# A change to a kernel

A Trainium2 kernel in raw Bass. Each change is traced through the code before it is run; then its result is given, and at the end why.

## The inputs

From the reference program:

~~~python
D_MODEL = 1024
BATCH = 1
SEQ = 256
DEPTH = 2
CTX_LEN = 256
GRID_W = 64
EPS = 1e-6
BR_WIDTH = D_MODEL // 2
N_BRANCH = 3
DA_SUB = 64
DA_VDIM = 2 * DA_SUB
DA_HEADS = BR_WIDTH // DA_VDIM
DA_QK = DA_HEADS * 2 * DA_SUB
BLOCK_Q = 128
ROPE_BASE = 10000.0
ROPE_NF = DA_SUB // 4
HY_WIDTH = BR_WIDTH
HY_SHORT = 3
HY_BANDS = 16
HY_EMB = 1 + 2 * HY_BANDS
HY_HIDDEN = 64
HY_TARGET = 1e-2
HY_FAST_DECAY = 0.3
HY_SLOW_DECAY = 1.5
HY_MIN_DECAY = math.log(HY_TARGET) / HY_SLOW_DECAY
HY_MAX_DECAY = math.log(HY_TARGET) / HY_FAST_DECAY
GM_WIDTH = BR_WIDTH
GM_GROUPS = 8
GM_CHUNK = 128
COL_K = 0
COL_V = COL_K + DA_QK
COL_Q = COL_V + BR_WIDTH
COL_GA = COL_Q + DA_QK
COL_HY = COL_GA + BR_WIDTH
COL_GB = COL_HY + 3 * HY_WIDTH
COL_GM = COL_GB + BR_WIDTH
COL_GC = COL_GM + 2 * GM_WIDTH
COL_MG = COL_GC + BR_WIDTH
COL_END = COL_MG + N_BRANCH * D_MODEL
DEPTH_2 = 1
HEAD_DIM = 64
ROPE_DIM = HEAD_DIM // 4
ROPE_THETA = 500000.0
NORM_EPS = 1e-6
ATTN_SCALE = HEAD_DIM ** -0.5
def setup_inputs(seed=0):
    out = dict(first_inputs(seed))
    for name, value in second_inputs(seed + 1).items():
        if name != "x":
            out[name + "_2"] = value
    return out
def setup_inputs(seed=0):
    import zlib
    import numpy as np
    out = dict(_drawn_inputs(seed))
    spreads = {}
    factors = {'ada_b': 2.77,
     'da_lambda': 6.628,
     'da_subln': 5.5,
     'hy_short_b': 3.892,
     'gm_ln_g': 8.0,
     'gm_ln_b': 8.0,
     'gm_bs': 3.044,
     'nsa_q_gain_2': 6.534,
     'nsa_kc_gain_2': 8.0,
     'nsa_ks_gain_2': 8.0,
     'nsa_kw_gain_2': 8.0,
     'nsa_pe_k_2': 8.0,
     'nsa_pe_v_2': 3.997,
     'moba_q_gain_2': 6.482,
     'moba_k_gain_2': 7.4,
     'g_ple_2': 3.849}
    for name, (base, spread) in spreads.items():
        noise = np.random.default_rng([zlib.crc32(name.encode()), seed]).standard_normal(out[name].shape)
        drawn = base * np.exp(spread * noise) if base else spread * noise
        out[name] = __import__('jax').numpy.asarray(drawn.astype(out[name].dtype))
    for name, factor in factors.items():
        out[name] = (out[name] * factor).astype(out[name].dtype)
    return out
~~~

## The kernel

This version passes the check below. Parts that the changes do not touch are left out, as marked.

~~~python
import math
import numpy as np
import concourse.bass as bass
from concourse import mybir
F32 = mybir.dt.float32
F32R = mybir.dt.float32r
I32 = mybir.dt.int32
ACT = mybir.ActivationFunctionType
ALU = mybir.AluOpType
AXX = mybir.AxisListType.X
P = 128
D = 1024
KT = D // P
TOK = 256
# ... lines 15 to 20 left out
RAW = 4
SPLIT = 4
# ... lines 23 to 35 left out
FRONT = 4 * len(FRONT_ADA)
LANDINGS = 8
# ... lines 38 to 74 left out
        self.t, self.kind, self.l, self.j, self.n, self.use = t, kind, l, j, n, use
def plan():
    tiles, extra, uses = [], {}, 0
# ... lines 78 to 109 left out
        for kind in ("q", "k") if l else ("k", "q"):
# ... lines 111 to 176 left out
    for pair in range(4):
# ... lines 178 to 192 left out
class Kernel:
# ... lines 194 to 198 left out
    def __init__(self, nc, ins, out):
        self.nc, self.ins, self.out = nc, ins, out
        self.tiles, self.extra = plan()
        self.first = {}
        for T in self.tiles:
# ... lines 204 to 206 left out
        M, G = self.M, self.G
# ... lines 208 to 212 left out
    def mark(self, sem, *key):
        self.count[sem] = self.count.get(sem, 0) + 1
        if self.dry:
            assert key not in self.table, key
            self.table[key] = (sem, self.count[sem])
            return None, 1
        assert self.table[key] == (sem, self.count[sem]), key
        return self.sems[sem], 1
    def at(self, *key):
        if self.dry:
            return None, 0
        sem, value = self.table[key]
        return self.sems[sem], value
# ... lines 226 to 255 left out
    def memory(self):
        nc, sb = self.nc, self.sb
        self.G = [nc.alloc_psum_tensor(f"gemm_bank{i}", [P, 512], F32) for i in range(4)]
        self.M = [nc.alloc_psum_tensor(f"misc_bank{i}", [P, 512], F32) for i in range(4)]
        self.raw = sb("raw", [P, RAW, 1024])
        self.whi = sb("whi", [P, SPLIT, 1024], F32R)
        self.wlo = sb("wlo", [P, SPLIT, 1024], F32R)
        self.x = sb("x", [P, KT, ALL])
        at = nc.sbuf_base
# ... lines 265 to 267 left out
        at = nc.sbuf_base
        self.arena = sb("arena", [P, 24, ALL])
        self.arena_r = nc.alloc_sbuf_tensor_at("arena_r", [P, 24, ALL], F32R, offset=at)
        at = nc.sbuf_base
# ... lines 272 to 350 left out
    def hi(self, k, s):
        return self.halves[:, k, s * ALL:s * ALL + TOK]
    def lo(self, k, s):
        return self.halves[:, k, s * ALL + TOK:s * ALL + ALL]
# ... lines 355 to 358 left out
    def three(self, out, w_hi, w_lo, r_hi, r_lo, first, last):
        mm = self.pe.matmul
        mm(out, w_lo, r_hi, start=first, stop=False)
        mm(out, w_hi, r_lo, start=False, stop=False)
        return mm(out, w_hi, r_hi, start=False, stop=last)
    def pe_feature_joined(self, T, bank, hi, lo, begun=None):
# ... lines 365 to 372 left out
    def pe_bank(self, use):
        if use >= 4:
            self.pe.wait_ge(*self.at("evac", use - 4))
        return self.G[use % 4]
    def pe_part(self, T, part):
        s = T.t % SPLIT
        if part == 0:
            self.pe.wait_ge(*self.at("tile_lo", T.t))
# ... lines 381 to 384 left out
        if part == 2:
            m.then_inc(*self.mark("tile_used", "used", T.t))
    def pe_some(self, T, a, b):
        s = T.t % SPLIT
        if a == 0:
            self.pe.wait_ge(*self.at("tile_lo", T.t))
# ... lines 391 to 394 left out
        if b == KT:
            m.then_inc(*self.mark("tile_used", "used", T.t))
            self.pe_next += 1
    def pe_feature(self, T, bank, hi, lo, begun=None, col=0):
# ... lines 399 to 416 left out
    def pe_tile(self, T):
        pe, s = self.pe, T.t % SPLIT
        hi, lo = self.whi[:, s, :], self.wlo[:, s, :]
        lead = T.t == self.first[T.kind, T.l]
        kind, j = T.kind, T.j
        if kind == "ada":
            pe.wait_ge(*self.raw_landed(T.t))
        else:
            pe.wait_ge(*self.at("tile_lo", T.t))
# ... lines 426 to 438 left out
        elif kind == "bgate":
            if j >= 2:
                pe.wait_ge(*self.at("evac", T.use - 2))
            m = self.pe_feature(T, self.G[j % 2], hi, lo)
        elif kind in ("k", "q", "hy", "gu", "gate", "esel", "zc", "head", "wout", "wout2", "pgate"):
            begun = {"k": ("h", T.l), "wout": ("merged", T.l), "zc": ("hn", "g_mix"), "wout2": ("merged", 2), "pgate": ("hn", "g_ple")}.get(kind)
            if kind == "pgate" and j == 3:
                pe.wait_ge(*self.at("rstd", "g_ple"))
            m = self.pe_feature(T, self.pe_bank(T.use), hi, lo, begun if lead else None)
        elif kind in ("v", "gv", "vm", "vsg"):
            ntt, width = T.n // P, 280 if kind == "vsg" else 512
            order = [(i, kk) for i in range(ntt) for kk in range(2)] if j == 3 else [(i, kk) for kk in range(2) for i in range(ntt)]
            for i, kk in order:
                if j == 0 and kk == 0:
                    self.pe_bank(T.use + i)
                k, c = 2 * j + kk, slice(kk * 512, kk * 512 + width)
                if T.l:
                    tk = slice(i % 2 * P, (i % 2 + 1) * P)
                    h_hi, h_lo = self.hi(k, i // 2)[:, tk], self.lo(k, i // 2)[:, tk]
                else:
                    tk = slice(i * P, (i + 1) * P)
                    h_hi, h_lo = self.hhi[:, k, tk], self.hlo[:, k, tk]
                m = self.three(self.G[(T.use + i) % 4][:, 0:width], h_hi, h_lo, hi[:, c], lo[:, c], k == 0, k == KT - 1)
                if k == KT - 1 and i < ntt - 1:
                    m.then_inc(*self.mark("pe_rows", "row_done", T.t, i))
        elif kind == "term":
            br, pair = j
            for o in range(2):
                b = self.pe_bank(T.use + o)
                for k in range(BT):
                    if pair == 0 and o == 0:
                        pe.wait_ge(*self.at("gated", T.l, 4 * br + k))
                    c = slice((o * BT + k) * P, (o * BT + k + 1) * P)
                    m = self.three(b[:, 0:T.n], hi[:, c], lo[:, c], self.arena_r[:, 8 * br + k, 0:T.n], self.arena_r[:, 8 * br + 4 + k, 0:T.n], k == 0, k == BT - 1)
        elif kind == "sel":
            m = self.pe_feature(T, self.M[T.use % 4], hi, lo)
        elif kind == "cmp":
            which, g = j
            if g == 0:
                pe.wait_ge(*self.at("cmp_lo", which))
                self.pe_bank(T.use)
            b = self.G[T.use % 4]
            for q in range(4):
                jj, c = 4 * g + q, slice(q * 256, (q + 1) * 256)
                m = self.three(b[0:2 * NCMP, 0:256], self.cmp_xh[:, jj, :], self.cmp_xl[:, jj, :], hi[:, c], lo[:, c], jj == 0, jj == 15)
        elif kind == "up":
            pair, br = j
            if lead:
                pe.wait_ge(*self.at("evac", T.use - 1))
            for o in range(2):
                b = self.pe_bank(T.use + o)
                for k in range(BT):
                    if lead and o == 0:
                        pe.wait_ge(*self.at("att_lo", k))
                    c = slice((o * BT + k) * P, (o * BT + k + 1) * P)
                    m = self.three(b[:, 0:TOK], hi[:, c], lo[:, c], self.hi(br * BT + k, 1), self.lo(br * BT + k, 1), k == 0, k == BT - 1)
        elif kind == "ffg":
            m = self.pe_feature_joined(T, self.pe_ff_gate(T), hi, lo, ("hn", "g_ffn") if lead else None)
        elif kind == "ffu":
            m = self.pe_feature_joined(T, self.pe_bank(T.use), hi, lo)
        elif kind == "down":
            if j == 0:
                pe.wait_ge(*self.at("evac", self.tiles[T.t - 1].use))
            pe.wait_ge(*self.at("ffn_lo", j))
            for o in range(KT):
                c = slice(o * P, (o + 1) * P)
                pe.matmul(self.out_banks[o][:, :], hi[:, c], self.ah_al[:, j, :], start=(j == 0), stop=False)
                m = pe.matmul(self.out_banks[o][:, 0:TOK], lo[:, c], self.ah[:, j, :], start=False, stop=(j == FT - 1))
        elif kind == "pproj":
            if j == 0:
                pe.wait_ge(*self.at("ple_lo"))
            for o in range(4):
                if j == 0:
                    pe.wait_ge(*self.at("down_r", 4 + o))
                for k in range(2):
                    c = slice((o * 2 + k) * P, (o * 2 + k + 1) * P)
                    t = slice(k * TOK, (k + 1) * TOK)
                    m = self.three(self.M[o][:, j * TOK:(j + 1) * TOK], hi[:, c], lo[:, c], self.ph[:, t], self.pl[:, t], k == 0, k == 1)
        m.then_inc(*self.mark("tile_used", "used", T.t))
    def pe_turn(self, l, g):
# ... lines 519 to 527 left out
        else:
            b = self.pe_bank(self.extra["ada", l, g])
# ... lines 530 to 535 left out
    def ada_bank(self, T):
        return self.M[2] if (T.l, T.j[0]) in ASIDE else self.G[T.use % 4]
    def pe_ff_gate(self, T):
        if T.use >= 4:
            self.pe.wait_ge(*self.at("evac", T.use - 4))
        if T.j == 2:
            self.pe.wait_ge(*self.at("rstd", "g_ffn"))
        return self.M[T.use % 4]
    def pe_sum(self, stage, k, n, first=None, last=None):
        if stage in POOLED:
            if k == KT - 1:
                self.pe_pooled(stage, n)
            return
        first, last = k == 0 if first is None else first, k == KT - 1 if last is None else last
        self.pe.wait_ge(*self.at("sq", stage, k))
        self.pe.matmul(self.sum_bank.get(stage, self.M[0])[:, 0:n], self.c["mean_all"], self.tmp[:, k % 2, 0:n], start=first, stop=last).then_inc(*self.mark("pe_sum", "summed", stage, k))
    def pe_pooled(self, stage, n):
# ... lines 553 to 556 left out
        self.pe.matmul(bank, self.c["mean_all"], self.tmp[:, (KT - 1) % 2, 0:n], start=False, stop=True).then_inc(*self.mark("pe_sum", "summed", stage, KT - 1))
    def first_square(self, s, k):
        return self.arena[:, 12 + k, self.half(s)]
    def pe_first_sum(self, k):
        self.pe.wait_ge(*self.at("sq", "x0", 0, k))
        m = self.pe.matmul(self.M[0][:, self.half(0)], self.c["mean_all"], self.first_square(0, k), start=(k == 0), stop=(k == KT - 1))
        if k == KT - 1:
            m.then_inc(*self.mark("pe_sum", "summed", "x0", 0))
    def pe_first_pooled(self):
# ... lines 566 to 568 left out
        pe.matmul(self.M[0][:, self.half(1)], self.c["mean_all"], self.sq_sum[:, self.half(1)], start=True, stop=True).then_inc(*self.mark("pe_sum", "summed", "x0", 1))
# ... lines 570 to 597 left out
    def spec_bank(self, l, i):
        if l == 0:
            return self.M[i]
        return self.M[1 + i] if i < 3 else self.G[self.extra["spec", 1] % 4]
    def pe_spec(self, l):
# ... lines 603 to 606 left out
        for part in range(2):
            for par in range(2):
                if l and part and par:
                    self.pe_bank(self.extra["spec", 1])
# ... lines 611 to 624 left out
    def pe_quad(self):
        pe, n = self.pe, 0
        tiles = self.tiles[FRONT:FRONT + 4]
        for step, (i, k) in enumerate(QUAD):
            T = tiles[i]
            s, c = T.t % SPLIT, slice(k * P, (k + 1) * P)
            if k == 0:
                pe.wait_ge(*self.at("tile_lo", T.t))
                self.pe_bank(T.use)
# ... lines 634 to 636 left out
            m = self.three(self.G[T.use % 4][:, 0:T.n], self.whi[:, s, c], self.wlo[:, s, c], self.hhi[:, k, 0:T.n], self.hlo[:, k, 0:T.n], k == 0, k == KT - 1)
            if k == KT - 1:
                m.then_inc(*self.mark("tile_used", "used", T.t))
# ... lines 640 to 645 left out
        assert self.pe_next == FRONT
        self.pe_next += 4
    def rows(self, l, g):
        return self.front_rows if (l, g) in self.FRONT_GROUPS else self.late_rows
    def half(self, s):
        return slice(s * TOK, (s + 1) * TOK)
    def pe_cross_sum(self, s, k):
        self.pe.wait_ge(*self.at("sq", ("res", 0, s), k))
        self.pe.matmul(self.M[0][:, self.half(s)], self.c["mean_all"], self.tmp[:, k % 2, self.half(s)], start=(k == 0), stop=(k == KT - 1)).then_inc(*self.mark("pe_sum", "summed", ("res", 0, s), k))
    def pe_cross_queries(self, tiles, last_ada):
        n = 0
        for step, (i, k) in enumerate(QUAD):
            T = tiles[i]
            if k == 0:
                self.pe.wait_ge(*self.at("tile_lo", T.t))
                self.pe_bank(T.use)
# ... lines 662 to 665 left out
            if k == KT - 1:
                m.then_inc(*self.mark("tile_used", "used", T.t))
# ... lines 668 to 671 left out
    def pe_cross_keys(self, T, side, lead):
        if side == 0:
            self.pe.wait_ge(*self.at("tile_lo", T.t))
            self.pe_bank(T.use)
# ... lines 676 to 679 left out
        if side:
            m.then_inc(*self.mark("tile_used", "used", T.t))
    def pe_cross_step(self, T, k, side):
        w, s = slice(k * P, (k + 1) * P), T.t % SPLIT
        return self.three(self.G[T.use % 4][:, self.half(side)], self.whi[:, s, w], self.wlo[:, s, w], self.hi(k, side), self.lo(k, side), k == 0, k == KT - 1)
    def pe_cross(self):
        queries, moving, keys = (self.tiles[self.pe_next + 4 * i:self.pe_next + 4 * i + 4] for i in range(3))
        for k in range(KT):
            self.pe_cross_sum(0, k)
        for T in moving[:3]:
# ... lines 690 to 694 left out
        self.pe_next += 12
# ... lines 696 to 707 left out
    def pe_scores(self, l, u):
        (q_off, k_off, nkeys), h, i = self.units(l)[u]
        pe, q = self.pe, slice(q_off + i * P, q_off + (i + 1) * P)
        if u:
            pe.wait_ge(*self.at("exp", l, u - 1, 1))
        for m in range(2):
            r = slice(m * 64, (m + 1) * 64)
            mm = pe.matmul(self.M[m][:, 0:nkeys], self.Q[r, h, q], self.K[r, h, k_off:k_off + nkeys], start=True, stop=True)
        mm.then_inc(*self.mark("pe_att", "scores", l, u))
    def pe_attention(self, l):
# ... lines 718 to 724 left out
        for u in range(n):
# ... lines 726 to 729 left out
            else:
                T = self.tiles[self.pe_next]
# ... lines 732 to 734 left out
            if l == 0 and u % 2:
                self.pe_next += 1
# ... lines 737 to 749 left out
            if i == 1:
                pe.wait_ge(*self.at("wt", l, u))
                if u == 1:
                    pe.wait_ge(*self.at("evac", self.tiles[self.first["v", l]].use + 3))
# ... lines 754 to 782 left out
    def pe_conv(self, l):
        pe, seqs = self.pe, 1 if l else 2
        hy, ut, freq = self.arena[:, 0:12, :], self.arena[:, 12:16, :], self.freq
# ... lines 786 to 789 left out
        for s in range(seqs):
            for t in range(2):
                b = self.M[(2 * s + t) % 4]
                for c in range(BT):
                    m = pe.transpose(b[:, c * P:(c + 1) * P], hy[:, 4 + c, s * TOK + t:(s + 1) * TOK:2], self.ident)
# ... lines 795 to 797 left out
        for s in range(seqs):
# ... lines 799 to 804 left out
            if s + 1 < seqs:
                self.pe_rows(self.tiles[self.pe_next], 0, 4)
            pe.wait_ge(*self.at("spec", l, s))
            for c in range(BT):
                b, ch = self.M[c], slice(c * P, (c + 1) * P)
# ... lines 810 to 813 left out
            if s + 1 < seqs:
                self.pe_rows(self.tiles[self.pe_next], 4, 8)
    def pe_rows(self, T, a, b):
        s = T.t % SPLIT
        if a == 0:
            self.pe.wait_ge(*self.at("tile_lo", T.t))
        for kk, i in [(kk, i) for kk in range(2) for i in range(4)][a:b]:
            k, c, tk = 2 * T.j + kk, slice(kk * 512, kk * 512 + 512), slice(i * P, (i + 1) * P)
            if k == 0:
                self.pe_bank(T.use + i)
            m = self.three(self.G[(T.use + i) % 4][:, :], self.hhi[:, k, tk], self.hlo[:, k, tk], self.whi[:, s, c], self.wlo[:, s, c], k == 0, k == KT - 1)
        if b == 8:
            m.then_inc(*self.mark("tile_used", "used", T.t))
            self.pe_next += 1
    def pe_gmlp(self, l):
        pe, ntt = self.pe, 2 if l else 4
        vt = self.arena[:, 20:24, :]
        for t in range(ntt):
# ... lines 832 to 838 left out
            for j in range(BT):
                for g in range(2):
                    half = slice(g * 64, g * 64 + 64)
                    m = pe.matmul(self.M[t][half, j * P:(j + 1) * P], vt[:, t, j * P + g * 64:j * P + g * 64 + 64], self.gm_ws[:, 2 * j + g, :], start=True, stop=True, tile_position=(0, g * 64))
            m.then_inc(*self.mark("pe_gmlp", "mix", l, t))
    def pe_block1(self, l):
# ... lines 845 to 859 left out
        for o in range(KT):
# ... lines 861 to 865 left out
            if o:
                self.pe_sum(("out", l), o - 1, n)
# ... lines 868 to 873 left out
        self.pe_sum(("out", l), KT - 1, n)
# ... lines 875 to 880 left out
        for k in range(KT):
            self.pe_sum(("res", l), k, n)
# ... lines 883 to 886 left out
    def pe_heads(self, count):
        for _ in range(count):
            n = self.tiles[self.pe_next].j
# ... lines 890 to 918 left out
    def pe_pair_scores(self, p):
# ... lines 920 to 923 left out
        tiles = ((j, 6), (j, 7), (8 + j, 12 + j))
        for first, second in ((2, 0), (0, 1), (1, 2)) if i else ((0, 0), (1, 1), (2, 2)):
            for ab, kind in ((0, first), (1, second)):
                (qt, kt), r = tiles[kind], slice(ab * 64, ab * 64 + 64)
# ... lines 928 to 947 left out
    def pe_pair_values(self, p):
        i, j = divmod(p, 4)
        pe, mm, bank, n = self.pe, self.pe.matmul, self.pair_banks[p % 2][0], i + 1
        halves = [slice(ab * 64, ab * 64 + 64) for ab in range(2)]
# ... lines 952 to 957 left out
        for kind in range(2):
# ... lines 959 to 967 left out
    def pe_block2(self):
# ... lines 969 to 1016 left out
        self.pe_tiles(1)
        pe.wait_ge(*self.at("evac", self.tiles[self.first["vsg", 2]].use + 1))
        for p in range(8):
            self.pe_tiles(1)
            if p == 0:
                pe.wait_ge(*self.at("spread_mul", 5))
            if p < 7:
                self.pe_pair_scores(p + 1)
            self.pe_pair_turn(p)
            if p == 0:
                self.pe_cmp_weights()
# ... lines 1028 to 1037 stand in the diff
        self.pe_tiles(1)
        for i in range(3):
            self.pe_sum("g_ple", i, TOK)
        self.pe_tiles(1)
        for i in range(3, 7):
            self.pe_sum("g_ple", i, TOK)
        for o in range(4):
            pe.wait_ge(*self.at("down_r", o))
# ... lines 1046 to 1051 stand in the diff
        pe.wait_ge(*self.at("cmp_silu", which))
        for o in range(2):
            m = pe.transpose(b[:, o * 2 * NCMP:(o + 1) * 2 * NCMP], self.cmp_rows[:, o * P:(o + 1) * P], self.ident[0:2 * NCMP, 0:2 * NCMP])
        m.then_inc(*self.mark("pe_cmp", "cmp_turned", which))
    def tensor_program(self):
        pe = self.pe
        self.pe_next = 0
        self.pe_front()
        for l in range(DEPTH):
            self.pe_block1(l)
        self.pe_block2()
        assert self.pe_next == len(self.tiles)
# ... lines 1064 to 1070 left out
    def act_hi(self):
        t, act = self.act_next, self.act
        if t < len(self.tiles) and self.tiles[t].kind != "ada":
            act.wait_ge(*self.raw_landed(t))
            if t >= FRONT + SPLIT:
                held = t - SPLIT
                while held > FRONT + SPLIT and self.tiles[held].kind == "ada":
                    held -= SPLIT
                act.wait_ge(*self.at("used", held))
            act.activation(self.whi[:, t % SPLIT, :], self.raw_tile(t), ACT.Copy).then_inc(*self.mark("tile_hi", "tile_hi", t))
        self.act_next += 1
    def act_tiles(self, n, split=True):
        for _ in range(n):
            if split:
# ... lines 1085 to 1087 left out
    def act_tile(self, T):
        act, kind, l, j, n = self.act, T.kind, T.l, T.j, T.n
        b = self.G[T.use % 4]
        if kind == "ada":
            g, q = j
            if q == 3 and (l, g) not in self.BESIDE:
                act.wait_ge(*self.at("used", T.t))
# ... lines 1095 to 1106 left out
        elif kind in ("k", "q", "zc"):
            act.wait_ge(*self.at("used", T.t))
            dst = {"k": self.K, "q": self.Q}[kind][:, j, 0:n] if kind != "zc" else self.Z[:, 4 + j, :]
            act.activation(dst, b[:, 0:n], ACT.Copy).then_inc(*self.mark("act_evac", "evac", T.use))
        elif kind in ("v", "gv", "vm", "vsg"):
            if j == 3:
                for i in range(n // P):
                    act.wait_ge(*(self.at("row_done", T.t, i) if i < n // P - 1 else self.at("used", T.t)))
                    b = self.G[(T.use + i) % 4]
# ... lines 1116 to 1125 left out
        elif kind == "hy":
            act.wait_ge(*self.at("used", T.t))
            act.activation(self.arena[:, j, 0:n], b[:, 0:n], ACT.Identity, bias=self.sw[l][:, j, 3:4], scale=self.sw[l][:, j, 1:2]).then_inc(*self.mark("act_hy", "hy_mid", l, j))
        elif kind == "gu":
            act.wait_ge(*self.at("used", T.t))
            act.activation(self.Q[:, j, 0:n], b[:, 0:n], ACT.Gelu).then_inc(*self.mark("act_evac", "evac", T.use))
        elif kind == "gate":
            act.wait_ge(*self.at("used", T.t))
# ... lines 1134 to 1139 left out
        elif kind == "esel":
            act.wait_ge(*self.at("used", T.t))
            act.activation(self.kept(j), b[:, 0:n], ACT.Tanh, scale=0.5).then_inc(*self.mark("act_evac", "evac", T.use))
        elif kind == "sel":
            act.wait_ge(*self.at("used", T.t))
# ... lines 1145 to 1151 left out
        elif kind == "wout":
            act.wait_ge(*self.at("used", T.t))
            act.wait_ge(*self.at("mod_gate", l))
            self.act_sq(("out", l), j, n, b[:, 0:n]).then_inc(*self.mark("act_sq", "sq", ("out", l), j))
            for s in range(n // TOK):
                t = slice(s * TOK, (s + 1) * TOK)
                m = act.activation(self.branch_out(j, s), b[:, t], ACT.Identity, bias=self.c["zero"], scale=self.mods[l][:, 16 + j, s:s + 1])
            m.then_inc(*self.mark("act_evac", "evac", T.use))
        elif kind == "head":
            act.wait_ge(*self.at("used", T.t))
# ... lines 1162 to 1166 left out
        elif kind == "cmp" and j[1] == 3:
            act.wait_ge(*self.at("used", T.t))
            act.activation(self.cmp_rows, b[0:2 * NCMP, 0:256], ACT.Tanh, scale=0.5)
            act.activation(self.cmp_lin, b[0:2 * NCMP, 0:256], ACT.Copy).then_inc(*self.mark("act_evac", "evac", T.use))
        elif kind == "bgate":
            act.wait_ge(*self.at("used", T.t))
            act.activation(self.bsel[j], self.G[j % 2][:, 0:TOK], ACT.Tanh, scale=0.5).then_inc(*self.mark("act_evac", "evac", T.use))
        elif kind == "up" and j[1] == 1:
            for o in range(2):
                k = 2 * j[0] + o
                act.wait_ge(*self.at("up_sum", k))
                act.activation(self.hi(k, 0), self.acc2[:, k, :], ACT.Copy, scale=0.5).then_inc(*self.mark("act_half", "up_hi", k))
        elif kind == "wout2":
            if j >= 2:
                act.wait_ge(*self.at("pooled", "g_ffn", max(1, j - 2)))
            act.wait_ge(*self.at("evac", T.use))
            act.activation(self.tmp[:, j % 2, 0:TOK], self.x[:, j, 0:TOK], ACT.Square).then_inc(*self.mark("act_sq", "sq", "g_ffn", j))
            act.activation(self.hi(j, 1), self.x[:, j, 0:TOK], ACT.Copy, scale=self.c["g_ffn"][:, j:j + 1]).then_inc(*self.mark("act_half", "hn_hi", "g_ffn", j))
        elif kind == "ffg":
            if j == 0:
                self.act_root("g_ffn", TOK)
            if j >= 2:
                act.wait_ge(*self.at("ffn_lo", j - 2))
            act.wait_ge(*self.at("used", T.t))
# ... lines 1191 to 1193 left out
        elif kind == "ffu":
            th = self.tmp[:, T.use % 2, TOK:ALL]
            act.wait_ge(*self.at("used", T.t))
# ... lines 1197 to 1202 left out
    def act_beside(self, l, g):
        T = next(T for T in self.tiles if T.kind == "ada" and T.l == l and T.j == (g, 3))
        self.act.wait_ge(*self.at("used", T.t))
# ... lines 1206 to 1233 left out
    def act_front(self):
# ... lines 1235 to 1246 left out
        self.act_tiles(8, split=False)
        for _ in range(AHEAD + FRONT):
            self.act_hi()
    def act_first(self):
        self.act_tiles(1, split=False)
# ... lines 1252 to 1265 left out
    def act_attention(self, l):
# ... lines 1267 to 1270 left out
        for u in range(n):
# ... lines 1272 to 1283 left out
            elif u % 2:
                self.act_tiles(1, split=False)
# ... lines 1286 to 1296 left out
    def act_conv(self, l):
# ... lines 1298 to 1304 left out
        for s in range(seqs):
            for part in range(2):
                act.wait_ge(*self.at("fwd", l, s, part, 1))
                if s:
                    act.wait_ge(*self.at("split", l, s - 1, part))
# ... lines 1310 to 1314 left out
            if l or s + 1 < seqs:
                self.act_tiles(1, split=False)
    def ln_moments(self, ntt):
        return self.stat[:, 20:20 + 2 * ntt].rearrange("p (t v) -> p t v", v=2), self.stat[:, 28:28 + ntt]
    def act_gmlp(self, l):
# ... lines 1320 to 1327 left out
        if l == 0:
            self.act_tiles(1, split=False)
        self.act_tiles(LN_FILL[l][-1] - (l == 0))
    def act_h(self):
        for k in range(KT):
            if k == KT // 2:
                self.act_tiles(8, split=False)
# ... lines 1335 to 1345 left out
    def act_h_sum(self, k):
# ... lines 1347 to 1351 left out
        for s in range(2):
            c = slice(s * TOK, (s + 1) * TOK)
            m = act.activation(t[:, c], self.arena[:, 12 + k, c], ACT.Identity, scale=self.modA[:, k, s:s + 1], bias=self.mods[0][:, k, s:s + 1])
        m.then_inc(*self.mark("act_h", "h_sum", 0, k))
    def act_hn(self, gain):
        for k in range(KT):
            self.act.wait_ge(*self.at("hn_sum", gain, k))
            self.act.activation(self.hi(k, 0), self.tmp[:, (0, 1, 3, 4)[k % 4], 0:TOK], ACT.Copy).then_inc(*self.mark("act_half", "hn_hi", gain, k))
# ... lines 1360 to 1366 left out
    def act_cross_h(self, s):
        for k in range(KT):
            self.act.wait_ge(*self.at("h_sum", 1, s, k))
            self.act.activation(self.hi(k, s), self.tmp[:, (0, 1, 3, 4)[k % 4], self.half(s)], ACT.Identity, bias=self.mods[1][:, k, s:s + 1]).then_inc(*self.mark("act_half", "h_hi", 1, s, k))
            if s == 0 and k == 3:
                self.act_beside(*CROSS_ADA)
    def act_cross(self):
# ... lines 1374 to 1392 left out
        self.act_tiles(4, split=False)
# ... lines 1394 to 1396 left out
    def act_block1(self, l):
        act, n = self.act, TOK if l else ALL
        if l:
            self.act_tiles(1, split=False)
# ... lines 1401 to 1414 left out
        act.wait_ge(*self.at("evac", self.tiles[self.act_done - 1].use))
# ... lines 1416 to 1444 left out
    def act_cmp_turn(self, which):
        use = self.extra["turn", which]
        self.act.wait_ge(*self.at("cmp_turned", which))
        hid, to = self.G[use % 4][:, 0:4 * NCMP].rearrange("p (o n) -> p o n", o=2), self.cmp_hid[:]
# ... lines 1449 to 1472 left out
    def act_block2(self):
# ... lines 1474 to 1479 left out
        act.wait_ge(*self.at("evac", self.tiles[self.act_done - 1].use))
# ... lines 1481 to 1483 left out
        self.act_tiles(1, split=False)
        self.act_hi()
        act.wait_ge(*self.at("used", self.tiles[self.act_done - 1].t))
# ... lines 1487 to 1526 left out
        act.wait_ge(*self.at("used", self.act_done - 1))
        for i in range(2):
            self.act_down_low(i)
        for i, o in enumerate(self.DORDER):
# ... lines 1531 to 1533 left out
            act.activation(self.hi(o, 0), self.x[:, o, 0:TOK], ACT.Copy, scale=self.c["g_ple"][:, o:o + 1]).then_inc(*self.mark("act_half", "hn_hi", "g_ple", o))
# ... lines 1535 to 1560 left out
    def dve_lo(self):
        t, dve = self.dve_next, self.dve
        if t < len(self.tiles) and self.tiles[t].kind != "ada":
            dve.wait_ge(*self.at("tile_hi", t))
            dve.tensor_tensor(self.wlo[:, t % SPLIT, :], self.raw_tile(t), self.whi[:, t % SPLIT, :].bitcast(F32), ALU.subtract).then_inc(*self.mark("tile_lo", "tile_lo", t))
        self.dve_next += 1
    def dve_tiles(self, n, split=True):
        for _ in range(n):
            if split:
                self.dve_lo()
            self.dve_tile(self.tiles[self.dve_done])
            self.dve_done += 1
    def dve_tile(self, T):
        dve, kind, l, j, n = self.dve, T.kind, T.l, T.j, T.n
        b = self.G[T.use % 4]
        if kind == "hy":
# ... lines 1577 to 1581 left out
            dve.scalar_tensor_tensor(o3[:, :, 0:TOK - 1], b3[:, :, 1:TOK], sw[:, j, 2:3], o3[:, :, 0:TOK - 1], ALU.mult, ALU.add).then_inc(*self.mark("dve_evac", "evac", T.use))
# ... lines 1583 to 1588 left out
            dve.scalar_tensor_tensor(self.arena_r[:, slot + 4, 0:n], th, 0.5, self.arena_r[:, slot, 0:n].bitcast(F32), ALU.mult, ALU.subtract).then_inc(*self.mark("dve_evac", "evac", T.use))
            self.also("gated", l, j)
        elif kind == "sel":
            br, pair, o = j
            th, acc = self.tmp[:, T.use % 2, 0:n], self.y[:, 2 * pair + o, 0:n]
            dve.wait_ge(*self.at("sel_tanh", T.use))
            if br == 0:
                dve.scalar_tensor_tensor(acc, th, 1.0, b[:, 0:n], ALU.add, ALU.mult).then_inc(*self.mark("dve_evac", "evac", T.use))
            else:
                self.own(dve.scalar_tensor_tensor(th, th, 1.0, b[:, 0:n], ALU.add, ALU.mult))
                dve.tensor_tensor(acc, acc, th, ALU.add).then_inc(*self.mark("dve_evac", "evac", T.use))
            if br == 2 and 2 * pair + o:
                self.dve_merged(l, 2 * pair + o - 1, n)
        elif kind == "term" and l and 4 * j[0] + j[1] < KEPT_SEL:
            dve.wait_ge(*self.at("used", T.t))
            for o in range(2):
                k = 2 * j[1] + o
                acc, th, term = self.y[:, k, 0:n], self.kept(KT * j[0] + k), self.G[(T.use + o) % 4][:, 0:n]
                if j[0] == 0:
                    dve.scalar_tensor_tensor(acc, th, 1.0, term, ALU.add, ALU.mult).then_inc(*self.mark("dve_evac", "evac", T.use + o))
                else:
                    self.own(dve.scalar_tensor_tensor(th, th, 1.0, term, ALU.add, ALU.mult))
                    dve.tensor_tensor(acc, acc, th, ALU.add).then_inc(*self.mark("dve_evac", "evac", T.use + o))
# ... lines 1612 to 1617 left out
        elif kind == "up":
            pair, br = j
            dve.wait_ge(*self.at("used", T.t))
            for o in range(2):
                k = 2 * pair + o
                dst = self.tmp[:, o, 0:TOK] if br else self.acc2[:, k, :]
                dve.scalar_tensor_tensor(dst, self.bsel[br * 8 + k], 1.0, self.G[(T.use + o) % 4][:, 0:TOK], ALU.add, ALU.mult).then_inc(*self.mark("dve_evac", "evac", T.use + o))
            if br:
                dve.wait_ge(*self.at("evac", T.use + 1))
                for o in range(2):
                    k = 2 * pair + o
                    dve.tensor_tensor(self.acc2[:, k, :], self.acc2[:, k, :], self.tmp[:, o, 0:TOK], ALU.add).then_inc(*self.mark("dve_up", "up_sum", k))
                    dve.wait_ge(*self.at("up_hi", k))
                    dve.scalar_tensor_tensor(self.lo(k, 0), self.acc2[:, k, :], 0.5, self.hi(k, 0).bitcast(F32), ALU.mult, ALU.subtract).then_inc(*self.mark("dve_half", "merged", 2, k))
        elif kind == "wout2":
            dve.wait_ge(*self.at("used", T.t))
            dve.tensor_tensor(self.x[:, j, 0:TOK], self.x[:, j, 0:TOK], b[:, 0:TOK], ALU.add).then_inc(*self.mark("dve_evac", "evac", T.use))
            if j:
                self.dve_half("g_ffn", j - 1, 1)
        elif kind == "ffg":
            if j == 0:
                self.dve_rstd("g_ffn", TOK)
# ... lines 1640 to 1649 left out
            dve.tensor_tensor(up, b[:, 0:TOK], up, ALU.add).then_inc(*self.mark("dve_evac", "evac", T.use))
# ... lines 1651 to 1654 left out
        elif kind == "pgate":
            if j == 0:
                self.dve_rstd("g_ple", TOK)
            dve.wait_ge(*self.at("used", T.t))
            dve.tensor_tensor(self.y[:, j, 0:TOK], b[:, 0:TOK], self.tmp[:, 2, 0:TOK], ALU.mult).then_inc(*self.mark("dve_evac", "evac", T.use))
            if j:
                self.dve_out(j - 1)
    def dve_merged(self, l, k, n):
        self.dve.wait_ge(*self.at("merged_hi", l, k))
        self.dve.scalar_tensor_tensor(self.ml[:, k, 0:n], self.y[:, k, 0:n], 0.5, self.mh[:, k, 0:n].bitcast(F32), ALU.mult, ALU.subtract).then_inc(*self.mark("dve_half", "merged", l, k))
# ... lines 1665 to 1669 left out
    def dve_ffn_lo(self, f):
        th = self.tmp[:, self.tiles[self.first["ffu", 2] + 2 * f].use % 2, TOK:ALL]
        self.dve.wait_ge(*self.at("ffn_hi", f))
        self.dve.scalar_tensor_tensor(self.al[:, f, :], th, 0.5, self.ah[:, f, :].bitcast(F32), ALU.mult, ALU.subtract).then_inc(*self.mark("dve_half", "ffn_lo", f))
    def dve_half(self, gain, k, s):
        self.dve.wait_ge(*self.at("hn_hi", gain, k))
        self.dve.scalar_tensor_tensor(self.lo(k, s), self.x[:, k, 0:TOK], self.c[gain][:, k:k + 1], self.hi(k, s).bitcast(F32), ALU.mult, ALU.subtract).then_inc(*self.mark("dve_half", "hn", gain, k))
    def dve_turned(self, l, g):
        aside = (l, g) in ASIDE
        aside = aside or (l, g) in self.BESIDE
        bank = self.turn_bank(l, g) if aside else self.G[self.extra["ada", l, g] % 4]
# ... lines 1681 to 1752 left out
    def dve_front(self):
# ... lines 1754 to 1763 left out
        self.dve_tiles(FRONT, split=False)
# ... lines 1765 to 1774 left out
    def dve_first(self):
        self.dve_tiles(2, split=False)
# ... lines 1777 to 1793 left out
    def dve_rope(self, l, a, b):
        v = self.dve
        for j in range(a, b):
            ap, rot = (self.K, self.Q)[j // 4][:, j % 4, 0:TOK], self.tmp[:, j % 2, 0:TOK]
            v.wait_ge(*self.at("evac", self.tiles[self.first["kq"[j // 4], l]].use + j % 4))
# ... lines 1799 to 1808 left out
    def dve_weights(self, l, u):
        v, st, units = self.dve, self.stat, self.units(l)
        nkeys, c = units[u][0][2], 10 * (u % 2)
        v.wait_ge(*self.at("exp", l, u, 1))
        self.own(v.reciprocal(st[:, c + 6:c + 8], st[:, c + 4:c + 6]))
        v.tensor_tensor(st[:, c + 7:c + 8], st[:, c + 7:c + 8], self.lam_e[l][:, 3:4], ALU.mult)
        self.own(v.tensor_scalar(self.tmp[:, 0, 0:nkeys], self.tmp[:, 0, 0:nkeys], st[:, c + 6:c + 7], None, ALU.mult))
        if u:
            v.wait_ge(*self.at("w_turned", l, u - 1))
        v.scalar_tensor_tensor(self.tmp[:, 2, 0:nkeys], self.tmp[:, 1, 0:nkeys], st[:, c + 7:c + 8], self.tmp[:, 0, 0:nkeys], ALU.mult, ALU.add).then_inc(*self.mark("dve_att", "weights", l, u))
    def dve_attention(self, l):
        v, st, units = self.dve, self.stat, self.units(l)
# ... lines 1821 to 1829 stand in the diff
            if u + 1 < n:
                self.dve_maxima(l, u + 1)
            if l:
                self.dve_lo()
                if u + 1 < n:
                    self.dve_weights(l, u + 1)
                self.dve_tiles(1, split=False)
            elif u % 2:
                self.dve_lo()
                self.dve_lo()
            elif u:
                self.dve_tiles(2, split=False)
                self.dve_tiles(1)
            if l == 0 and u in (4, 8, 12):
                self.dve_turned(*self.LATE_ADA[u // 4 - 1])
                if u == 8:
                    self.dve_mod_gate(0)
        if l == 0:
            self.dve_tiles(2, split=False)
            self.dve_tiles(2)
            self.dve_turned(*self.LATE_ADA[3])
        if l:
            self.dve_tiles(1)
        nt = TOK if l else ALL
# ... lines 1854 to 1861 stand in the diff
    def dve_conv(self, l):
        v, seqs = self.dve, 1 if l else 2
# ... lines 1864 to 1870 stand in the diff
        self.dve_lo()
        v.wait_ge(*self.at("kern", l, 1))
        for s in range(seqs):
            if s:
                v.wait_ge(*self.at("inv", l, s - 1, BT - 1))
            for part in range(2):
                even, odd = self.M[2 * part][:, :], self.odd[:, part, :]
                v.wait_ge(*self.at("fwd", l, s, part, 0))
                v.wait_ge(*self.at("odd", l, s, part))
                v.tensor_tensor(freq[:, 2 * part, :], even, odd, ALU.add)
# ... lines 1881 to 1884 left out
                m.then_inc(*self.mark("dve_conv", "split", l, s, part))
# ... lines 1886 to 1888 left out
            v.wait_ge(*self.at("split", l, s, 0))
            v.tensor_tensor(yre, re, self.kre, ALU.mult)
            v.wait_ge(*self.at("split", l, s, 1))
# ... lines 1892 to 1901 left out
            v.tensor_tensor(freq[:, 3, :], yim[:, 0, :], yim[:, 1, :], ALU.add).then_inc(*self.mark("dve_conv", "spec", l, s))
            self.dve_tiles(2)
            o = slice(s * TOK, (s + 1) * TOK)
            for c in range(BT):
# ... lines 1906 to 1910 left out
                v.tensor_tensor(yb, yb, hy[:, c, o], ALU.mult).then_inc(*self.mark("dve_conv", "conv_y", l, s, c))
# ... lines 1912 to 1918 left out
    def dve_gmlp(self, l):
        v, st, ntt, early = self.dve, self.stat, 2 if l else 4, 1 if l else 2
        moments, roots = self.ln_moments(ntt)
        for t in range(ntt):
            v.wait_ge(*self.at("evac", self.tiles[self.first["gv", l]].use + t))
# ... lines 1924 to 1933 left out
        for _ in range(early):
            self.dve_lo()
        for t in range(ntt):
# ... lines 1937 to 1939 left out
            else:
                self.dve_tiles(early, split=False)
# ... lines 1942 to 1944 left out
            r, tm = slice(t * P, (t + 1) * P), self.tmp[:, 0, :]
# ... lines 1946 to 1962 left out
    def dve_mod_half(self, part):
        v, mod = self.dve, self.mods[0]
        half = slice(4 * part, 4 * part + 4)
# ... lines 1966 to 1981 left out
    def dve_h_sum(self, k):
# ... lines 1983 to 1985 left out
        for s in range(2):
            c = slice(s * TOK, (s + 1) * TOK)
# ... lines 1988 to 1993 left out
    def dve_h(self):
        v = self.dve
        self.dve_h_sum(0)
        self.dve_lo()
# ... lines 1998 to 2000 left out
        self.dve_lo()
        self.dve_h_lo(2)
        self.dve_lo()
        self.dve_h_lo(3)
        self.dve_lo()
# ... lines 2006 to 2020 left out
    def dve_hn(self, gain):
        v, slots = self.dve, (0, 1, 3, 4)
        self.dve_rstd({"g_mix": ("res", 1)}.get(gain, gain), TOK)
        for k in range(KT + 1):
# ... lines 2025 to 2027 left out
            if k:
                q = k - 1
                v.wait_ge(*self.at("hn_hi", gain, q))
                v.tensor_tensor(self.lo(q, 0), self.tmp[:, slots[q % 4], 0:TOK], self.hi(q, 0).bitcast(F32), ALU.subtract).then_inc(*self.mark("dve_half", "hn", gain, q))
# ... lines 2032 to 2041 left out
    def dve_cross_h(self, s):
        v, c, mod = self.dve, self.half(s), self.mods[1]
        for k in range(KT + 1):
            if k < KT:
                v.scalar_tensor_tensor(self.tmp[:, (0, 1, 3, 4)[k % 4], c], self.x[:, k, c], self.modA[:, k, s:s + 1], self.tmp[:, 2, c], ALU.mult, ALU.mult).then_inc(*self.mark("dve_h", "h_sum", 1, s, k))
            if k:
                q = k - 1
                v.wait_ge(*self.at("h_hi", 1, s, q))
                v.scalar_tensor_tensor(self.lo(q, s), self.tmp[:, (0, 1, 3, 4)[q % 4], c], mod[:, q, s:s + 1], self.hi(q, s).bitcast(F32), ALU.add, ALU.subtract).then_inc(*self.mark("dve_half", "h", 1, s, q))
    def dve_cross(self):
        self.dve_lo()
# ... lines 2053 to 2056 left out
        self.dve_lo()
# ... lines 2058 to 2063 left out
        for _ in range(8):
            self.dve_lo()
# ... lines 2066 to 2068 left out
    def dve_block1(self, l):
        v, n = self.dve, TOK if l else ALL
        if l:
            self.dve_tiles(10, split=False)
# ... lines 2073 to 2089 left out
        self.dve_tiles(1, split=False)
# ... lines 2091 to 2119 left out
    def dve_compress(self, which):
        v, pe_t = self.dve, self.c[f"pe_{which}"]
        v.wait_ge(*self.at("cmp_pair", which))
        for g in range(2):
            for half in range(2):
                jj = slice(8 * half, 8 * half + 8)
# ... lines 2126 to 2183 left out
    def dve_pair_lo(self, p):
        j = p - 4
        self.dve.wait_ge(*self.at("att_hi", j))
        self.dve.scalar_tensor_tensor(self.halves[:, j:j + 5:4, ALL + TOK:2 * ALL], self.Y[:, :, j, :], 1.0, self.halves[:, j:j + 5:4, ALL:ALL + TOK].bitcast(F32), ALU.mult, ALU.subtract).then_inc(*self.mark("dve_half", "att_lo", j))
    def dve_gates(self):
        v, gates = self.dve, self.gates
        v.wait_ge(*self.at("evac", self.tiles[self.first["vsg", 2]].use + 1))
# ... lines 2191 to 2198 left out
    def dve_block2(self):
# ... lines 2200 to 2230 left out
        for g in range(2):
            r = slice(64 * g, 64 * g + 64)
# ... lines 2233 to 2254 left out
        self.own(v.tensor_scalar(total, total, 1e-30, None, ALU.max))
        v.reciprocal(total, total)
        self.dve_gates()
        for p in range(8):
            self.dve_pair_weights(p)
            if p == 0:
                self.dve_cmp_weights()
            if p < 7:
                self.dve_pair_maxima(p + 1)
            self.dve_tiles(1)
# ... lines 2265 to 2272 stand in the diff
        self.dve_half("g_ffn", KT - 1, 1)
        self.dve_tiles(2 * FT)
        self.dve_ffn_lo(FT - 1)
        v.wait_ge(*self.at("ple_hi"))
        v.scalar_tensor_tensor(self.pl, self.ple, 1.0, self.ph.bitcast(F32), ALU.mult, ALU.subtract).then_inc(*self.mark("dve_half", "ple_lo"))
        self.dve_tiles(FT)
        v.wait_ge(*self.at("used", self.dve_done - 1))
        for i in range(KT + 1):
            if i == 4:
                self.dve_tiles(1)
# ... lines 2283 to 2319 left out
    def gpsimd_program(self):
        pool, ins = self.pool, self.ins
        for l in range(DEPTH):
# ... lines 2323 to 2334 left out
            if l == 0:
                pool.wait_ge(*self.at("merged", 0, KT - 1))
# ... lines 2337 to 2343 left out
        self.pool_sums("g_ffn", TOK)
# ... lines 2345 to 2347 left out
    def sync_program(self):
# ... lines 2349 to 2351 left out
        first, second = FRONT - LANDINGS, FRONT + RAW
        for t in [*range(first), *range(FRONT, second), *range(first, FRONT), *range(second, len(self.tiles))]:
            if first <= t < FRONT:
                sp.wait_ge(*self.at("used", t - LANDINGS))
            elif t >= second:
                sp.wait_ge(*self.at("used" if self.tiles[t - RAW].kind == "ada" else "tile_lo", t - RAW))
# ... lines 2358 to 2391 left out
def _layout(i):
    tiles = []
    def merged(l, ws, gates):
        for br, (w, g) in enumerate(zip(ws, gates)):
            b, s = _columns(w), _columns(g)
            for pair in range(4):
                tiles.append(np.concatenate([b[2 * pair], b[2 * pair + 1]], axis=1)[None])
                if l == 0 or 4 * br + pair >= KEPT_SEL:
                    tiles.append(s[2 * pair:2 * pair + 2])
    def ada(l, a, b):
        tiles.append(i["ada_w"][l].reshape(4, 2, P, 6, BR).transpose(3, 0, 2, 1, 4)[a:b].reshape(-1, P, 1024))
    for l in range(DEPTH):
# ... lines 2404 to 2412 left out
        hy = _columns(w[:, 2048:3584])
        if l == 0:
            tiles.append(hy[0:2])
            for m in range(2, 10):
# ... lines 2417 to 2419 left out
                tiles[at] = np.concatenate([hy[m:m + 1], tiles[at][2 * (m % 2):2 * (m % 2) + 2]])
            tiles.append(hy[10:])
        else:
            tiles.append(hy)
# ... lines 2424 to 2438 left out
        merged(l, list(i["w_branch"][l]), [w[:, 5632 + b * D:5632 + (b + 1) * D] for b in range(3)])
# ... lines 2440 to 2465 left out
    tiles.append(np.stack(ups, axis=1).reshape(8, P, 1024))
# ... lines 2467 to 2469 left out
    tiles.append(np.stack([g, u], axis=1).reshape(2 * FT, P, D))
# ... lines 2471 to 2492 left out
    for n in ("g_mix", "g_ffn", "g_ple"):
# ... lines 2494 to 2537 left out
        packed, at = np.zeros((P, sum(c for _, _, c in parts)), f), 0
# ... lines 2539 to 2554 left out
~~~

## The check

Each version is built for the chip and then run in the instruction-level simulator with its race detector on. The run must end, and the outputs must be finite and agree with the reference within bounds. A version can fail by a data race, a semaphore race, a deadlock, NaN or inf, wrong values, a read of memory that it has not written, or a refusal by the build. The simulator fills memory that was never written with NaN and refuses most reads of bytes that still belong to an earlier tile.

## Change 1, to the kernel above

~~~diff
--- before.py
+++ after.py
@@ -1028,10 +1028,10 @@
             self.pe_tiles(1)
             self.pe_pair_values(p)
         self.pe_tiles(8)
-        for o in range(KT):
+        self.pe_out_pair()
+        for o in range(2, KT):
             self.pe_tiles(1)
-            if o:
-                self.pe_sum("g_ffn", o - 1, TOK)
+            self.pe_sum("g_ffn", o - 1, TOK)
         self.pe_tiles(1)
         self.pe_sum("g_ffn", KT - 1, TOK)
         self.pe_tiles(2 * FT - 1 + FT)
@@ -1046,6 +1046,21 @@
         self.pe_tiles(1)
         self.pe_sum("g_ple", 7, TOK)
         self.pe_tiles(KT - 1)
+    def pe_out_pair(self):
+        pair = self.tiles[self.pe_next:self.pe_next + 2]
+        for a, b in ((0, 6), (6, KT)):
+            for T in pair:
+                s = T.t % SPLIT
+                if a == 0:
+                    self.pe.wait_ge(*self.at("tile_lo", T.t))
+                    self.pe_bank(T.use)
+                for k in range(a, b):
+                    c = slice(k * P, (k + 1) * P)
+                    self.pe.wait_ge(*self.at("merged", 2, k))
+                    m = self.three(self.G[T.use % 4][:, 0:TOK], self.whi[:, s, c], self.wlo[:, s, c], self.hi(k, 0), self.lo(k, 0), k == 0, k == KT - 1)
+                if b == KT:
+                    m.then_inc(*self.mark("tile_used", "used", T.t))
+        self.pe_next += 2
     def pe_cmp_turn(self, which):
         pe = self.pe
         b = self.pe_bank(self.extra["turn", which])
@@ -1821,9 +1836,11 @@
         n = len(units)
         v.wait_ge(*self.at("lam", l))
         self.dve_maxima(l, 0)
-        self.dve_tiles(1)
+        self.dve_lo()
+        self.dve_weights(l, 0)
+        self.dve_tiles(1, split=False)
         for u in range(n):
-            if u == 0 or l == 0:
+            if u and l == 0:
                 self.dve_weights(l, u)
             if l:
                 self.dve_tiles(FILL[0][u])
@@ -1854,8 +1871,10 @@
         v.wait_ge(*self.at("head_root", l))
         r = self.tmp[:, 2, 0:P]
         v.reciprocal(r, r).then_inc(*self.mark("dve_att", "head_r", l))
-        self.dve_tiles(1)
+        self.dve_lo()
         for h in range(HEADS):
+            if h == 2:
+                self.dve_tiles(1, split=False)
             yh = self.y[:, h, 0:nt]
             v.wait_ge(*self.at("head_spread", l, h))
             v.scalar_tensor_tensor(yh, yh, self.subg[l][:], self.M[1 + h % 2][:, 0:nt], ALU.mult, ALU.mult).then_inc(*self.mark("dve_att", "head_out", l, h))
@@ -1864,7 +1883,7 @@
         n = seqs * TOK
         hy, freq, t = self.arena[:, 0:12, :], self.freq, self.tmp[:, 0:2, :]
         yre, yim = hy[:, 8:10, :], hy[:, 10:12, :]
-        v.wait_ge(*self.at("evac", self.tiles[self.first["hy", l] + 11].use))
+        v.wait_ge(*self.at("evac", [T for T in self.tiles if T.kind == "hy" and T.l == l][-1].use))
         for c in range(BT):
             v.tensor_tensor(hy[:, 4 + c, 0:n], hy[:, 4 + c, 0:n], hy[:, 8 + c, 0:n], ALU.mult).then_inc(*self.mark("dve_conv", "x1v", l, c))
         self.dve_tiles(2)
@@ -2265,8 +2284,9 @@
             if p > 4:
                 self.dve_pair_lo(p - 1)
             self.dve_pair_values(p)
+            if p == 7:
+                self.dve_pair_lo(7)
             self.dve_tiles(1)
-        self.dve_pair_lo(7)
         v.wait_ge(*self.at("evac", self.tiles[self.dve_done - 1].use))
         self.dve_tiles(8)
         self.dve_tiles(KT)
~~~

### Trace

1. The hunks in order.
- `pe_block2`: the first two `wout2` tiles go to `pe_out_pair`; the loop starts at 2 and its `if o:` is gone. Touches G banks, whi/wlo slots, `tile_used`.
- New `pe_out_pair`: k 0..5 for both tiles, then k 6..7 for both.
- `dve_attention` start: `dve_lo`, `dve_weights(l, 0)`, then the tile without its split; the loop guard becomes `if u and l == 0`.
- Head scaling: `dve_lo` stays in front, the tile moves to h == 2.
- `dve_conv`: the evac wait names the last `hy` tile of the layer.
- `dve_block2`: `dve_pair_lo(7)` runs before the last `dve_tiles(1)` of p = 7.

2. Tile count on PE. Old: 8 `wout2` tiles in the loop, then one more. New: `self.pe_next += 2` plus six trips is also 8. The preceding `pe_tiles(8)` covers the `up` tiles (four pairs by two branches, stacked as `reshape(8, P, 1024)`), so `pair` is `wout2` j = 0 and 1.

3. Is a sum lost? The old loop called `pe_sum("g_ffn", 0..6)`; the new one calls 1..6, so k = 0 is missing. `pe_sum` returns for a stage in POOLED unless k == KT - 1. POOLED is not printed, but `self.pool_sums("g_ffn", TOK)` and ACT's wait on `("pooled", "g_ffn", max(1, j - 2))` put g_ffn there, and `pe_pooled` handles k = 7. The dropped call emitted nothing.

4. Banks in the pair. Let U be the use of `wout2` 0. The eight `up` tiles take 16 uses, the last being U-2 and U-1 (tile 7), with U-4 and U-3 for tile 6. `pe_bank(U)` waits evac U-4 and `pe_bank(U+1)` waits evac U-3, both from DVE's branch-0 evacuation of tile 6. The banks U%4 and (U+1)%4 differ, so two accumulation groups are open in different banks. By the Trainium skill's PSUM page a `first_mm` clears bits only in its own 2 KiB bank, so tile 1's start at k = 0 does not disturb tile 0. Within each tile k = 0 starts, k = 7 stops, and k = 6 continues with start False.

5. Operands. Each step waits `("merged", 2, k)`. DVE marks that on the write of `lo(k, 0)`, after waiting `up_hi`, ACT's write of `hi(k, 0)`. The matmuls read exactly `hi(k, 0)` and `lo(k, 0)`, 256 columns. Tile 1 has `wait_ge(tile_lo)` at a == 0. ACT writes `hi(j, 1)` only after evac of the `wout2` tile, so `up`'s reads of side 1 are past.

6. Could the new order lock? PE now needs tile 1's `tile_lo` before it can mark tile 0 used. ACT's hi for tile 1 waits used of t-4, an `up` tile. DVE runs `dve_lo` ahead of `dve_tile`: the iteration for `wout2` 0 splits a later tile before `wait used`, so with AHEAD at least 1 the split of tile 1 comes first. The value of AHEAD is left out, yet without such a lead the PE could hardly have run. Loading tile 1 needs `tile_lo` of t-RAW, already given. k = 6, 7 become merged when DVE serves `up` tile 7, which needs only PE work issued before the pair. No cycle.

7. Semaphore order: `used` is marked for T0, then T1, in the inner loop of the second pass, with one sem `tile_used`. Counts remain ascending. Slot reuse (tile t+4 waits used t) holds, since T0's mark follows its last matmul.

8. `dve_attention` start. For l = 0, `dve_weights(0, u)` runs for u = 0 in front and u = 1..15 in the loop; for l = 1, u = 0 in front and u+1 inside. Each unit is weighted once, in the same mark order. Weights wait `("exp", l, 0, 1)`, and `lam` was waited before. It writes `tmp` rows 0 and 2 and stat columns 4..7; the printed end of the `hy` evacuation works on `o3` and `b3`. Could exp(0) depend on the moved tile's evac? PE would have to be four uses past that tile before `pe_scores(l, 0)`. Lines 718 to 724 are left out, so this is a residual; the printed parts show no such wait.

9. Which tiles are these at l = 0? Counting DVE: 1 at the start, 3 at each even u from 2 to 14 (21), 2 + 2 after the loop, 1 in the heads. The layout is hy 0..1, eight triples of one hy and two ada tiles, then hy 10..11. Starting at hy 1: seven triples, then the eighth plus hy 10, then hy 11 in the heads. This fits `dve_turned` at u = 4, 8, 12 (two triples hold four ada tiles each).

10. `dve_conv` wait. At l = 0 the old `first + 11` lies inside the triples. The new one names hy 11, evacuated by DVE at h == 2. Its mark precedes the conv wait in DVE's own program, since HEADS is 4 (`BR_WIDTH // 128`), so h == 2 occurs. Because the skill says program order does not make a same-engine read-after-write safe on VectorE, this wait matters for `hy[:, 8 + c]`, and it now covers hy 11. For l = 1 the 12 tiles are contiguous and both expressions give the same tile.

11. Does delaying hy 11 past h = 0, 1 block PE? DVE waits `head_spread` 0 and 1 first. PE needs evac of hy 11 only at use + 4, which belongs to conv filling. The spread lines (754 to 782) are left out; the printed `pe_rows` calls sit after the transposes, which need x1v. The tile reads G and writes arena, while the heads use M[1], M[2], y and tmp row 2: disjoint for an hy tile.

12. `dve_pair_lo(7)`: j = 3, waits `att_hi` 3, reads Y columns of j = 3 just written by `dve_pair_values(7)`. ACT makes att_hi from the same Y, so the wait carries that write. Delayed behind it: one `dve_lo` for a tile AHEAD of the current one, and a `bgate`-type tile with no printed DVE branch. ACT's own tile needs `used` of the current tile, which PE issues before `pe_pair_values(7)` and whose split is older. PE's `up` waits `att_lo` 3, now earlier. ACT's lines 1487 to 1526 are left out, but nothing printed makes att_hi 3 need the postponed split.

13. Weighing. No certain fault appears in the printed lines. The riskiest new access is the pair's reading of `lo(k, 0)` and `hi(k, 0)` with two groups open, closed by `self.pe.wait_ge(*self.at("merged", 2, k))` and by the distinct `self.G[T.use % 4]` banks. The leftover risk is a deadlock through unseen PE or ACT ordering around the moved DVE work. The forecast is a pass.

Verdict before the run: it passes the check (chance of passing: 86 in 100).

### Result

The version passed the check.

## Why change 1 passed

A near version failed with a data race:

~~~text
RaceCondition: Single-core race (core 0)
READ(arena) without proper synchronization with prior op WRITE(arena) which is DVE instruction #290, but this READ is only synchronized with DVE instructions through #289.
[cut]
~~~

From that version to this one:

~~~diff
--- before.py
+++ after.py
@@ -1884,5 +1884,5 @@
         hy, freq, t = self.arena[:, 0:12, :], self.freq, self.tmp[:, 0:2, :]
         yre, yim = hy[:, 8:10, :], hy[:, 10:12, :]
-        v.wait_ge(*self.at("evac", self.tiles[self.first["hy", l] + 11].use))
+        v.wait_ge(*self.at("evac", [T for T in self.tiles if T.kind == "hy" and T.l == l][-1].use))
         for c in range(BT):
             v.tensor_tensor(hy[:, 4 + c, 0:n], hy[:, 4 + c, 0:n], hy[:, 8 + c, 0:n], ALU.mult).then_inc(*self.mark("dve_conv", "x1v", l, c))
~~~

The weak place is `dve_conv` for layer 0. The `hy` branch of `dve_tile` has DVE finish the `hy` tiles in the arena, and the x1v multiplies then read `hy[:, 8 + c, 0:n]` on the same engine. The layer-0 layout is hy 0 and 1, eight triples of one hy and two ada tiles, then hy 10 and 11. So `self.first["hy", l] + 11` is hy 5, and its evac wait covers none of hy 6 to 11.

The change also moves the last hy tile, hy 11, from before the head loop to `if h == 2:`. The near version kept the old wait and raced: the READ of arena was ordered only through DVE #289, while #290 wrote. Likely #290 is hy 11's last evacuation write and the reader is the c = 3 multiply; the message names neither. The new wait takes the last tile whose kind is `hy` in that layer and closes it.

The old order passed with the same weak wait. Likely the later `head_spread` waits covered hy 11, because bank `self.M[1 + h % 2]` is reused only after a `head_out` marked behind that evacuation; the PE lines are left out. The deciding rule, that VectorE program order does not make a read after write safe, comes from the Trainium skill's VectorE page, and the message agrees.

The trace in hindsight. The forecast was right. Step 10 decided it: it saw that the old index lands inside the triples, that the new one names hy 11, and that same-engine order alone is not enough. It did not say that the old index is hy 5, nor what had protected hy 11 before the move.

Step 8 is false in "writes tmp rows 0 and 2 and stat columns 4..7": for unit 0, `dve_weights` writes stat columns 6 and 7 and only reads 4 and 5.

Steps 4, 6, 8, 11 and 12 rested partly on left-out lines: the use numbering, the value of AHEAD, the start of `pe_attention`, the spread code, and ACT's making of `att_hi`. The pass settles their deadlock doubts in the simulator; a chip was not run.

To carry over. When a same-engine write is moved later past other work, check that a wait or an explicit drain before its reader still covers that write, and recount any `first + n` index where other kinds of tile are interleaved.
